# A change to a kernel

A Trainium2 kernel in Tile. Each change is traced through the code before it is run; then its result is given, and at the end why.

## The inputs

From the reference program:

~~~python
D_MODEL = 1024
BATCH = 1
SEQ = 256
DEPTH = 1
SSD_EXPAND = 2
SSD_D_INNER = SSD_EXPAND * D_MODEL
SSD_HEAD_DIM = 64
SSD_HEADS = SSD_D_INNER // SSD_HEAD_DIM
SSD_GROUPS = 4
SSD_HEADS_PER_GROUP = SSD_HEADS // SSD_GROUPS
SSD_STATE = 128
SSD_CONV = 4
SSD_CHUNK = 128
SSD_CONV_CH = SSD_D_INNER + 2 * SSD_GROUPS * SSD_STATE
SSD_DT_MIN = 0.001
SSD_DT_MAX = 0.1
DA_HEAD_DIM = 64
DA_HEADS = D_MODEL // (2 * DA_HEAD_DIM)
DA_V_DIM = 2 * DA_HEAD_DIM
DA_WIDTH = DA_HEADS * 2 * DA_HEAD_DIM
Q_BLOCK = 128
N_BRANCH = 2
D_FF = 2816
EPS = 1e-6
IN_SIZES = [SSD_D_INNER, SSD_CONV_CH, SSD_HEADS, DA_WIDTH, DA_WIDTH, DA_WIDTH, N_BRANCH * D_MODEL]
D_IN_PROJ = sum(IN_SIZES)
IN_SPLITS = np.cumsum(IN_SIZES)[:-1].tolist()
kernel_name = "hybrid_ssd_diffattn_macaron_block"
~~~

The reference program's inputs, by name, type and shape:

~~~text
x: float32 [1, 256, 1024]
ffn1_pre_g: float32 [1, 1024]
ffn1_w_gate: float32 [1, 1024, 2816]
ffn1_w_up: float32 [1, 1024, 2816]
ffn1_w_down: float32 [1, 2816, 1024]
ffn1_post_g: float32 [1, 1024]
mix_pre_g: float32 [1, 1024]
w_in: float32 [1, 1024, 10272]
gate_b: float32 [1, 2048]
ssd_conv_w: float32 [1, 4, 3072]
ssd_conv_b: float32 [1, 3072]
ssd_dt_bias: float32 [1, 32]
ssd_A_log: float32 [1, 32]
ssd_D: float32 [1, 32]
ssd_norm_g: float32 [1, 2048]
ssd_w_branch: float32 [1, 2048, 1024]
da_lambda_q1: float32 [1, 64]
da_lambda_k1: float32 [1, 64]
da_lambda_q2: float32 [1, 64]
da_lambda_k2: float32 [1, 64]
da_subln_g: float32 [1, 128]
da_w_branch: float32 [1, 1024, 1024]
w_out: float32 [1, 1024, 1024]
mix_post_g: float32 [1, 1024]
ffn2_pre_g: float32 [1, 1024]
ffn2_w_gate: float32 [1, 1024, 2816]
ffn2_w_up: float32 [1, 1024, 2816]
ffn2_w_down: float32 [1, 2816, 1024]
ffn2_post_g: float32 [1, 1024]
~~~

## The kernel

This version passes the check below. Parts that the changes do not touch are left out, as marked.

~~~python
from contextlib import ExitStack
import concourse.bass as bass
import concourse.tile as tile
from concourse import mybir
from concourse._compat import with_exitstack
F32 = mybir.dt.float32
F32R = mybir.dt.float32r
AF = mybir.ActivationFunctionType
ALU = mybir.AluOpType
AX = mybir.AxisListType
SILU = "silu_and_others"
EXP_LN = "natural_log_exp_and_others"
SIGMOID = "sigmoid_and_others"
P = 128
T = 256
D = 1024
FF = 2816
KD = D // P
EPS = 1e-6
H_SSD = 32
H_ATT = 8
NEG = -1e30
K4_BUFS = 29
K3_BUFS = 4
K2_BUFS = 7
RAW_BUFS = 3
H_PAD, ACS_PAD = 32, 0
AHEAD = 3
WARM = 5
FILL = 2
TAIL = 3
BG_US = 3.15
QK_US = 2.4
GATE_US = 1.75
SSD_US = 1.55
DOWN = {"f1": "q1 p q2 p q3 ppp", "f2": "q1 p q2 p q3 ppp"}
FIRST, LAST = (1, 2, 3, 5, 7, 6, 4), (1, 6, 7, 2, 5, 3, 4)
BREAK, STOP = object(), object()
@with_exitstack
def tile_hybrid_layer(ctx: ExitStack, tc: tile.TileContext, x, ffn1_pre_g, ffn1_w_gate, ffn1_w_up,
                      ffn1_w_down, ffn1_post_g, mix_pre_g, w_in, gate_b, ssd_conv_w, ssd_conv_b,
                      ssd_dt_bias, ssd_A_log, ssd_D, ssd_norm_g, ssd_w_branch, da_lambda_q1,
                      da_lambda_k1, da_lambda_q2, da_lambda_k2, da_subln_g, da_w_branch, w_out,
                      mix_post_g, ffn2_pre_g, ffn2_w_gate, ffn2_w_up, ffn2_w_down, ffn2_post_g, out):
    nc = tc.nc
    const = ctx.enter_context(tc.tile_pool(name="const", bufs=1))
    sb = ctx.enter_context(tc.tile_pool(name="sb", bufs=1))
    ps = ctx.enter_context(tc.tile_pool(name="ps", bufs=1, space=bass.MemoryType.PSUM))
    dram = ctx.enter_context(tc.tile_pool(name="dram", bufs=1, space=bass.MemoryType.DRAM))
    def k4(shape, name, dt=F32):
        return sb.tile(shape, dt, tag="k4", name=name, bufs=K4_BUFS)
    def k3(shape, name, dt=F32):
        return sb.tile(shape, dt, tag="k3", name=name, bufs=K3_BUFS)
    def k2(shape, name, dt=F32):
        return sb.tile(shape, dt, tag="k2", name=name, bufs=K2_BUFS)
    def jk(shape, name):
        return sb.tile(shape, F32, tag="jk", name=name, bufs=2)
    def tiny(n, name):
        return sb.tile([P, n], F32, tag=f"tiny{n}", name=name, bufs=16 if n <= 2 else 10)
    def pj(name):
        return ps.tile([P, 512], F32, tag="pj", name=name, bufs=3)
    def pjt(name):
        return pj(name).rearrange("p (m t) -> p m t", m=2)
    def bg(shape, name):
        return ps.tile(shape, F32, tag="bg", name=name, bufs=5)
    class Quad:
        PLAIN = {1: 0, 5: 1, 2: 2, 3: 3}
        def __init__(self, i, w, k0, products):
            self.i, self.w, self.k0, self.sums, self.products = i, w, k0, {}, products
            self.uses = [[p for p in products if p in (1, 6)], [5], [p for p in products if p in (2, 4)], [3]]
        def quarter(self, n, p):
            self.uses[n].remove(p)
            return raws[self.i + n // 2][:, :, (n % 2) * 512:(n % 2 + 1) * 512]
        def of_dram(self, k, c):
            return self.w[self.k0 + k * T:self.k0 + (k + 1) * T, c * 512:(c + 1) * 512].rearrange(
                "(j p) c -> p j c", p=P)
        def added(self):
            nc.gpsimd.dma_start(raws[self.i][:, :, 512:], self.of_dram(0, 0), accum_op=ALU.add)
            t = self.sums[7] = k4([P, 2, 512], f"wt{self.i}7")
            nc.sync.dma_start(t, self.of_dram(0, 1))
            nc.gpsimd.dma_start(t, self.of_dram(1, 1), accum_op=ALU.add)
        def give_back(self):
            for j in range(2):
                if raws[self.i + j] is not None and not self.uses[2 * j] and not self.uses[2 * j + 1]:
                    raws[self.i + j] = None
                    load_to(self.i + j + 1 + RAW_BUFS)
        def sum_of(self, p):
            if p not in self.sums:
                n, m = {6: (0, 7), 4: (2, 6)}[p]
                m = self.sum_of(m)
                t = k4([P, 2, 512], f"wt{self.i}{p}")
                nc.vector.tensor_tensor(t, self.quarter(n, p), m, ALU.add)
                self.sums[p] = t
            return self.sums[p]
        def split(self, p):
            load_to(self.i + 2)
            hi = k4([P, 2, 512], f"wqh{self.i}{p}", F32R)
            src = self.quarter(self.PLAIN[p], p) if p in self.PLAIN else self.sum_of(p)
            nc.scalar.copy(hi, src)
            for later in self.products[self.products.index(p) + 1:][:1]:
                if later in (4, 6):
                    self.sum_of(later)
            lo = k4([P, 2, 512], f"wql{self.i}{p}", F32R)
            nc.vector.tensor_sub(lo, src, hi.bitcast(F32))
            self.give_back()
            return lambda kt: hi[:, kt, :], lambda kt: lo[:, kt, :]
    chunks, units, quads = [], [], {}
    def chunk(src, shape):
        units.append((len(chunks), None))
        chunks.append((src, shape))
    def t_chunk(w, k0, c0):
        chunk(w[k0:k0 + D, c0:c0 + T].rearrange("(j p) c -> p j c", p=P), [P, KD, T])
    def s_chunk(w, k0, c0):
        chunk(w[k0:k0 + 512, c0:c0 + 512].rearrange("(j p) c -> p j c", p=P), [P, 4, 512])
    def n_chunk(w, k0):
        chunk(w[k0:k0 + 2 * P, :].rearrange("(j p) c -> p j c", p=P), [P, 2, D])
    def quad(w, k0, products):
        n = len(units)
        for k in (k0, k0 + 2 * P):
            n_chunk(w, k)
        del units[n:]
        q = quads[len(chunks) - 2] = Quad(len(chunks) - 2, w, k0, products)
        units.extend((q, p) for p in products)
    down, QUADS = {}, {}
    for tag, plan in DOWN.items():
        QUADS[tag] = [int(c) for c in plan if c.isdigit()]
        rest = [j for j in range(FF // T) if j // 2 not in QUADS[tag]]
# ... lines 128 to 135 left out
    def ffn_chunks(tag, wg, wu, wd):
        for w in (wg, wu):
            for k0 in (0, 512):
                s_chunk(w[0], k0, 0)
        for j in range(2, FF // T):
            t_chunk(wg[0], 0, j * T)
            t_chunk(wu[0], 0, j * T)
        for kind, j in down[tag]:
            if kind == "q":
                quad(wd[0], j * 2 * T, LAST if j == QUADS[tag][-1] else FIRST)
            else:
                n_chunk(wd[0], j * T)
    ffn_chunks("f1", ffn1_w_gate, ffn1_w_up, ffn1_w_down)
    for c in range(2):
        for k0 in (0, 512):
# ... lines 151 to 169 left out
    for c in range(4):
        n_chunk(w_out[0], c * 2 * P)
    ffn_chunks("f2", ffn2_w_gate, ffn2_w_up, ffn2_w_down)
    raws, splits = [], []
    normed = {"lo": None, "cast": None}
    last_wlo = [None]
    def behind(m, what):
        if normed[what] is not None:
            tc.add_manual_dep(m.ins, normed[what].name, order, reason="behind a norm")
        return m
    taken = [0]
    def load_to(n):
        while len(raws) < min(n, len(chunks)):
            i = len(raws)
            src, shape = chunks[i]
            r = sb.tile(shape, F32, tag="raw", name=f"raw{i}", bufs=RAW_BUFS)
            nj = shape[1] // 4 if i == 0 else shape[1] // 2 if i < 4 else shape[1]
            for j in range(0, shape[1], nj):
                nc.sync.dma_start(r[:, j:j + nj, :], src[:, j:j + nj, :])
            raws.append(r)
            if i in quads:
                quads[i].added()
    def split_steps(ahead=True):
        i, _ = units[len(splits)]
        load_to(i + 1)
# ... lines 195 to 216 left out
    def split_to(n):
        while len(splits) < min(n, len(units)):
            of, p = units[len(splits)]
            if p is not None:
                splits.append(of.split(p))
                continue
            for _ in split_steps():
                pass
    def ahead_of(i, n):
        n *= 4
        while n > 0 and i < len(units):
            n -= 4 if units[i][1] is None else 1
            i += 1
        return i
    def take(ahead=AHEAD):
        i = taken[0]
        taken[0] += 1
        split_to(ahead_of(i, ahead))
        (of, p), w = units[i], splits[i]
        splits[i] = None
        if p is not None:
            return w
        his, los = w
        nj = chunks[of][1][1] // 2
        return (lambda j: his[j // nj][:, j % nj, :], lambda j: los[j // nj][:, j % nj, :])
    def split(hi, lo, src):
        nc.scalar.copy(hi, src)
        nc.vector.tensor_sub(lo, src, hi.bitcast(F32))
    def mm_t(acc, w, act, k0=0, first=True, last=True, ks=range(KD)):
        (wh, wl), (ah, al, _) = w, act
        acc = acc if isinstance(acc, list) else [acc[:, m, :] for m in range(2)]
        for m in range(2):
            cs = slice(m * P, (m + 1) * P)
            for j in ks:
                nc.tensor.matmul(acc[m], wh(j)[:, cs], ah(k0 + j), start=first and j == ks[0], stop=False)
                nc.tensor.matmul(acc[m], wh(j)[:, cs], al(k0 + j), start=False, stop=False)
            for j in ks:
                nc.tensor.matmul(acc[m], wl(j)[:, cs], ah(k0 + j), start=False, stop=last and j == ks[-1])
    def mm_w(dst, name, w, act, scale=None):
        (wh, wl), (ah, _, ahl) = w, act
        for m in range(2):
            acc = pj(f"{name}{m}")
            cs = slice(m * P, (m + 1) * P)
            for j in range(KD):
                if j:
                    nc.tensor.matmul(acc[:, :T], wl(j)[:, cs], ah(j), start=False, stop=False)
                nc.tensor.matmul(acc, wh(j)[:, cs], ahl(j), start=j == 0, stop=j == KD - 1)
                if not j:
                    nc.tensor.matmul(acc[:, :T], wl(j)[:, cs], ah(j), start=False, stop=False)
            if scale is None:
                nc.scalar.copy(dst[:, m, :], acc[:, T:])
                nc.vector.tensor_tensor(dst[:, m, :], acc[:, :T], dst[:, m, :], ALU.add)
# ... lines 269 to 271 left out
    def mm_nat(acc, w, act, k0, first, last, late):
        (wh, wl), (ah, al) = w, act
        pairs = [(ah, wh), (al, wh), (ah, wl)] if late == "w" else [(ah, wh), (ah, wl), (al, wh)]
        terms = [(p, j) for j in range(4) for p in pairs[:2]] if late == "w" else \
            [(p, j) for p in pairs[:2] for j in range(4)]
        terms += [(pairs[2], j) for j in range(4)]
        for i, ((a, b), j) in enumerate(terms):
            nc.tensor.matmul(acc, a(k0 + j), b(j), start=first and i == 0, stop=last and i == 11)
    def mm_both(accs, w, acts, k0, first, last, between={}):
        wh, wl = w
        his = [[(b, a, wh, j) for b in range(2) for a in acts[b]] for j in range(4)]
        los = [[(b, acts[b][0], wl, j) for b in range(2)] for j in range(4)]
        terms = his[0] + his[1] + los[0] + his[2] + los[1] + his[3] + los[2] + los[3]
        for i, (b, x_, w_, j) in enumerate(terms):
            nc.tensor.matmul(accs[b], x_(k0 + j), w_(j), start=first and j == 0 and w_ is wh and x_ is acts[b][0],
                             stop=last and j == 3 and w_ is wl)
            if i + 1 in between:
                between[i + 1]()
    act_since, act_fence, act_last, unit_done = [], [None], [None], {}
    order = mybir.DependencyInfo(mybir.DependencyClass.NoSync, mybir.DependencyReason.DATA)
    def act_table(name):
        f = nc.scalar.preload_act_table_set(name)
        for prev in act_since:
            tc.add_manual_dep(f.ins, prev, order, reason="activation table")
        act_since.clear()
        act_fence[0] = f.ins.name
    def act(*args, **kw):
        a = nc.scalar.activation(*args, **kw)
        if act_fence[0] is not None:
            tc.add_manual_dep(a.ins, act_fence[0], order, reason="activation table")
        act_since.append(a.ins.name)
        act_last[0] = a.ins
    order_of, ordered = [ExitStack()], [False]
    def own_order(*engines):
        if not ordered[0]:
            order_of[0].enter_context(tc.manual_schedule(engines=set(engines)))
            ordered[0] = True
    def free_order():
        order_of[0].close()
        ordered[0] = False
    PE, ACT, DVE, SP = (e.engine for e in (nc.tensor, nc.scalar, nc.vector, nc.sync))
    own_order(PE, ACT, DVE, SP)
    stage_a = const.tile([P, P], F32, name="stage_a")
    stage_b = const.tile([P, P], F32, name="stage_b")
    stage_f = const.tile([KD, P + H_PAD], F32, name="stage_f")[:, :P]
    nc.scalar.dma_start(stage_f, ffn1_pre_g[0].rearrange("(c p) -> c p", p=P))
    h = const.tile([P, 2, D], F32, name="h")
# ... lines 319 to 325 left out
    zeros = const.tile([P, P], F32, name="zeros")
    nc.vector.memset(zeros, 0.0)
    ident = const.tile([P, P], F32, name="ident")
# ... lines 329 to 331 left out
    small = const.tile([P, 2], F32, name="small")
# ... lines 333 to 335 left out
    ones = const.tile([P, P], F32, name="ones")
    nc.gpsimd.memset(ones, 1.0)
    pw = pj("warm")[:, :P]
    def warm(n):
        for i in range(n):
            nc.tensor.matmul(pw, zeros, zeros, start=True, stop=True)
    warm(WARM)
    cols_f = const.tile([P, KD], F32, name="cols_f")
# ... lines 344 to 346 left out
    cols_a = const.tile([P, P], F32, name="cols_a")
    col, gain_rows = {}, []
    row = 0
    for name, v in (("mx", mix_pre_g), ("f2", ffn2_pre_g),
                    ("ng", ssd_norm_g), ("cb", ssd_conv_b), ("sg", da_subln_g)):
        n = v.shape[1] // P
# ... lines 353 to 357 left out
    def new_u(tag):
        for i in range(2):
            uT[i] = sb.tile([P, 4, 2, T], F32R, tag="u8", name=f"u{i}_{tag}", bufs=2)
    act_u = (lambda j: uT[j // 4][:, j % 4, 0, :], lambda j: uT[j // 4][:, j % 4, 1, :],
             lambda j: uT[j // 4][:, j % 4, :, :])
    uh, ul, _ = act_u
    def sum_sq(ss, src, fold, name):
        junk = jk([P, 512], name)[:, :src.shape[1]]
        nc.scalar.activation(junk, src, AF.Square, scale=(fold / D) ** 0.5, accum_out=ss)
    def rstd_of(ss, fold, name):
        r = tiny(1, name)
        nc.gpsimd.tensor_scalar(r, ss[:, 0:1], ss[:, 1:2], fold * EPS, ALU.add, ALU.add)
        f = nc.gpsimd.tensor_tensor(r, r, nhalf, ALU.pow)
        last_pool[0] = f.ins
        return r
    last_pool, last_unit = [None], [None]
    def transposed(b, q, src, name):
        pu = bg([P, 4, P], f"pu_{name}{b}{q}")
        for i in range(4):
            nc.tensor.transpose(pu[:, i, :], src[:, i * P:(i + 1) * P], ident)
        return pu
    def gained(pu, q, g, hi, lo):
        for i in range(4):
            nc.scalar.activation(hi[:, i, :], pu[:, i, :], AF.Identity, scale=g(q * 4 + i))
        for i in range(4):
            nc.vector.scalar_tensor_tensor(lo[:, i, :], pu[:, i, :], g(q * 4 + i), hi[:, i, :].bitcast(F32),
                                           ALU.mult, ALU.subtract)
    def turn(b, q, src, g, to, name):
        pu = transposed(b, q, src, name)
        gained(pu, q, g, *to(q))
        return pu
    def in_u(b):
        bs = slice(b * P, (b + 1) * P)
        return lambda q: (uT[q][:, :, 0, bs], uT[q][:, :, 1, bs])
    def of_block(to):
        parts = [to(q) for q in range(2)]
        return lambda j: parts[j // 4][0][:, j % 4, :], lambda j: parts[j // 4][1][:, j % 4, :]
    def square(ss, b, q, tag, eng=None):
        src = h[:, b, halves[q]]
        if eng is nc.vector:
            nc.vector.scalar_tensor_tensor(jk([P, 512], f"sq_{tag}{b}{q}"), src, 1.0 / D, src, ALU.mult,
                                           ALU.mult, accum_out=ss[:, q:q + 1])
        else:
            sum_sq(ss[:, q:q + 1], src, 1.0, f"sq_{tag}{b}{q}")
    def rms(b, tag):
        ss = tiny(2, f"ss_{tag}{b}")
        for q in range(2):
            square(ss, b, q, tag)
        return rstd_of(ss, 1.0, f"r_{tag}{b}")
    def unit(b, q, r, tag, eng):
        un = k2([P, 512], f"un_{tag}{b}{q}")
        last_unit[0] = eng.tensor_scalar(un, h[:, b, halves[q]], r, None, ALU.mult).ins
        return un
    def diag(r, tag):
        dr = k2([P, P], f"dr_{tag}")
        last_pool[0] = nc.gpsimd.tensor_scalar(dr, ident, r, None, ALU.mult).ins
        return dr
    def on_rows(rb, dr, tag):
        nc.tensor.matmul(rb, ones, dr, start=True, stop=True)
        rbs = k2([P, P], f"rbs_{tag}")
        nc.scalar.copy(rbs, rb)
        return rbs
    def rescaled(pus, rbs, g, tag):
        out = []
        for q in range(2):
            us = k2([P, 4, P], f"us_{tag}{q}")
            for i in range(4):
                nc.vector.scalar_tensor_tensor(us[:, i, :], pus[q][:, i, :], g(q * 4 + i), rbs, ALU.mult,
                                               ALU.mult)
            out.append(us)
        return out
    def set_u(b, us):
        for q in range(2):
            split(*in_u(b)(q), us[q])
    def norm_half(n, b, q, acc, pg, fold, tag, cs=slice(0, 512)):
        if q == 0:
            n["ss"] = tiny(2, f"sp_{tag}{b}")
        sum_sq(n["ss"][:, q:q + 1], acc[:, cs], fold, f"jp_{tag}{b}{q}")
        if q == 0 and fold > 1.0:
            n["e"] = tiny(1, f"ep_{tag}{b}")
            nc.vector.tensor_scalar(n["e"], n["ss"][:, 0:1], fold * EPS, None, ALU.add)
        if ("og", q) not in n:
            n["og", q] = k2([P, 512], f"og_{tag}{b}{q}")
        n["mul"] = nc.vector.tensor_tensor(n["og", q][:, cs], acc[:, cs], pg[:, halves[q]][:, cs], ALU.mult).ins
    def norm_quarter(n, b, q, acc, pg, fold, tag, cs, after):
        ss, e = tiny(1, f"sq_{tag}{b}"), tiny(1, f"eq_{tag}{b}")
        sum_sq(ss, acc[:, cs], fold, f"jq_{tag}{b}{q}")
        n["og", q] = k2([P, 512], f"og_{tag}{b}{q}")
        m = nc.vector.tensor_tensor(n["og", q][:, cs], acc[:, cs], pg[:, halves[q]][:, cs], ALU.mult)
        tc.add_manual_dep(m.ins, after.ins.name, order, reason="behind the last products")
        nc.vector.tensor_scalar(e, ss, n["e"], None, ALU.add)
        n["e"] = e
    def rstd_act(ss, e, name):
        r = tiny(1, name)
        act(r, ss[:, 1:2], AF.Ln, bias=e)
        act(r, r, AF.Exp, scale=-0.5)
        return r
    def norm_end(n, b, fold, tag):
        if fold > 1.0:
            r = rstd_act(n["ss"], n["e"], f"rp_{tag}{b}")
            n["exp"] = act_last[0]
        else:
            r = rstd_of(n["ss"], fold, f"rp_{tag}{b}")
        for q in range(2):
            hq = h[:, b, halves[q]]
            n["h"] = nc.vector.scalar_tensor_tensor(hq, n["og", q], r, hq, ALU.mult, ALU.add).ins
    def load_gain(v, name):
        pg = k4([P, D], name)
        nc.gpsimd.dma_start(pg, v[0].partition_broadcast(P))
        return pg
    def mm_n(acc, acts, ready, turned, begun=lambda: None, pairs=None, begin=True, taken_all=lambda: None, norms=None,
             half=lambda b, q: None, quarters=(), tail=None):
        pairs = pairs or range(len(acts) // 2)
        n = len(pairs)
        held = []
        def one(i, w, parts, late=True, others=True, cs=slice(0, 512), to=None):
            wh, wl = w
            for kt in range(2):
                ah, al = acts[2 * pairs[i] + kt]
                for b, qs in parts:
                    ts = slice(b * P, (b + 1) * P)
                    for x_, w_ in ((ah, wh), (al, wh), (ah, wl)):
                        if not (late if kt == 1 and w_ is wl else others):
                            continue
                        for q in qs:
                            nc.tensor.matmul(acc[b][q][:, cs] if to is None else to, x_[:, ts],
                                             w_(kt)[:, halves[q]][:, cs],
                                             start=to is not None and kt == 0 and x_ is ah and w_ is wh or
                                             begin and i == 0 and kt == 0 and x_ is ah and w_ is wh,
                                             stop=i == n - 1 and kt == 1 and w_ is wl)
                if i == 0:
                    begun()
        for i in range(n):
            w = take(min(n - i, AHEAD))
            if i < n - TAIL:
                one(i, w, ((0, (0, 1)), (1, (0, 1))))
            else:
                held.append((i, w))
        taken_all()
        own_order(PE)
        for q in range(2):
            for i, w in held:
                one(i, w, ((0, (q,)),), late=not norms or q == 1 or i < n - 1)
                if norms and q == 1 and i == n - TAIL:
                    one(*held[-1], ((0, (0,)),), others=False)
                    half(0, 0)
            if not norms or q == 1:
                half(0, q)
        ready(0)
        split_to(ahead_of(taken[0], AHEAD - 2))
        if norms:
            normed["lo"] = norms[0]["h"]
        split_to(ahead_of(taken[0], AHEAD - 1))
        for q in range(2):
            for i, w in held:
                if q == 1 and i == n - TAIL:
                    turned()
                if quarters and q == 1 and i == n - 1:
                    for cs, to in zip(quarters, (None, tail)):
                        one(i, w, ((1, (q,)),), cs=cs, to=to)
                else:
                    one(i, w, ((1, (q,)),))
            half(1, q)
        if not norms:
            split_to(ahead_of(taken[0], AHEAD))
        ready(1)
        if norms:
            if len(splits) < len(units):
                steps = split_steps()
                normed["lo"] = norms[1]["mul"]
                next(steps)
                normed.update(lo=norms[1]["h"], cast=norms[1]["exp"])
                for _ in steps:
                    pass
            normed.update(unit_done)
    def sums_of(g, even, odd):
        bs = (slice(0, P), slice(P, T))
        v = k4([P, 4, 2, P], f"sv{g}")
        hi, lo = ((k3 if g < 3 else k4)([P, 3, 2, P], f"s{n}{g}", F32R) for n in "hl")
        more = k2([P, 2, 2, P], f"s4{g}", F32R)
        nc.vector.tensor_sub(v[:, 0], even[:, :, bs[1]], odd[:, :, bs[1]])
        nc.vector.tensor_sub(v[:, 2], even[:, :, bs[0]], even[:, :, bs[1]])
        nc.vector.tensor_sub(v[:, 1], v[:, 0], even[:, :, bs[0]])
        nc.vector.tensor_tensor(v[:, 3], odd[:, :, bs[0]], v[:, 1], ALU.add)
        split(hi, lo, v[:, 0:3])
        split(more[:, 0], more[:, 1], v[:, 3])
        return ([hi[:, i] for i in range(3)] + [more[:, 0]], [lo[:, i] for i in range(3)] + [more[:, 1]])
    def mm_quads(acts, sums, tag):
        bank = {p: bg([P, 512], f"acc_{tag}p{p}") for p in (2, 3, 5, 4, 8)}
        bank.update({p: pj(f"acc_{tag}p{p}") for p in (1, 6, 7)})
        acc = [[bank[2], bank[3]], [bank[4], bank[8]]]
        begun, n_quads = set(), max(n for n, (kind, j) in enumerate(down[tag]) if kind == "q") + 1
        of_quads = down[tag][:n_quads]
        def mm(p, x_, w_, last):
            nc.tensor.matmul(bank[p], x_, w_, start=p not in begun, stop=last and p in (1, 5, 6, 7))
            begun.add(p)
        for n, (kind, j) in enumerate(of_quads):
            last = n == n_quads - 1
            if kind == "p":
                wh, wl = take()
                for kt in range(2):
                    ah, al = acts[2 * j + kt]
                    for b in range(2):
                        ts = slice(b * P, (b + 1) * P)
                        for x_, w_ in ((ah, wh), (al, wh), (ah, wl)):
                            for q in range(2):
                                p = ((2, 3), (4, 8))[b][q]
                                mm(p, x_[:, ts], w_(kt)[:, halves[q]], False)
                continue
            sh, sl = sums[j]
            for p in LAST if last else FIRST:
                wh, wl = take()
                for kt in range(2):
                    if p in (1, 2, 4):
                        k, b = {1: (0, 0), 2: (2, 0), 4: (2, 1)}[p]
                        ah, al = (x_[:, b * P:(b + 1) * P] for x_ in acts[4 * j + k + kt])
                    else:
                        ah, al = (x_[{5: 0, 6: 1, 7: 2, 3: 3}[p]][:, kt, :] for x_ in (sh, sl))
                    for x_, w_ in ((ah, wh), (al, wh), (ah, wl)):
                        mm(p, x_, w_(kt), last and kt == 1 and w_ is wl)
            sums[j] = None
        p1, u2, u3, u4, c4 = (k2([P, 512], f"{n}_{tag}") for n in ("p1", "u2", "u3", "u4", "c4"))
        add = lambda o, a, b: nc.vector.tensor_tensor(o, a, b, ALU.add)
        def combine():
            nc.scalar.copy(p1, bank[1])
            m = add(u2, bank[6], p1)
            tc.add_manual_dep(m.ins, last_wlo[0].name, order, reason="behind the last chunk's weights")
            add(u3, bank[7], u2)
            nc.vector.tensor_sub(u4, bank[5], u2)
            nc.vector.tensor_sub(c4, bank[5], u3)
        return acc, [[p1, u4], [u3, c4]], combine, [j for kind, j in down[tag][n_quads:]]
    class Norm:
        def __init__(self, tag, g):
            self.tag, self.g, self.pus = tag, g, []
            new_u(tag)
            self.to0 = in_u(0)
            self.left = []
        def block0(self):
            for q in range(2):
                self.turn0(q)
            self.r0 = rms(0, self.tag)
        def turn0(self, q):
            self.pus.append(turn(0, q, h[:, 0, halves[q]], self.g, self.to0, self.tag))
        def unit1(self, scalar):
            if scalar:
                ss, e = tiny(2, f"ss_{self.tag}1"), tiny(1, f"e_{self.tag}1")
                square(ss, 1, 0, self.tag)
                nc.scalar.activation(e, ss[:, 0:1], AF.Identity, bias=eps_c)
                square(ss, 1, 1, self.tag)
                r = rstd_act(ss, e, f"r_{self.tag}1")
                unit_done["cast"] = act_last[0]
            else:
                r = rms(1, self.tag)
            self.un = [unit(1, q, r, self.tag, nc.vector) for q in range(2)]
            unit_done["lo"] = last_unit[0]
        def turn1(self, q):
            turn(1, q, self.un[q], self.g, in_u(1), self.tag)
        def products(self, evict, at):
# ... lines 616 to 618 left out
            for b in range(2):
                act = of_block(self.to0 if b == 0 else in_u(1))
                for i in range(2):
# ... lines 622 to 626 left out
                            f()
                    if b == 1:
                        evict(b, i, acc, None)
                    else:
                        self.left.append(lambda i=i, acc=acc: evict(0, i, acc, self.r0))
            free_order()
        def turns1(self):
            for q in range(2):
                self.turn1(q)
        def settle(self):
            for f in self.left:
                f()
            self.left.clear()
        def rescale(self):
            rbs = on_rows(bg([P, P], f"rb_{self.tag}"), diag(self.r0, self.tag), self.tag)
            set_u(0, rescaled(self.pus, rbs, self.g, self.tag))
    ov = out[0].rearrange("(b p) d -> p b d", p=P)
    def store(b):
        for q, eng in enumerate((nc.sync, nc.scalar)):
            eng.dma_start(ov[:, b, halves[q]], h[:, b, halves[q]])
    def ffn(post_v, tag, ready, turned, then, products):
        gu = []
        gh = k4([P, 4, T], f"gh_{tag}0", F32R)
        gl = k4([P, 4, T], f"gl_{tag}0", F32R)
        gu += [(gh[:, m, :], gl[:, m, :]) for m in range(4)]
        sgs = []
        def evict(b, i, acc, r):
            if i == 0:
                sgs.append(k2([P, 512], f"sg_{tag}b{b}"))
                act(sgs[b], acc, AF.Silu, scale=1.0 if r is None else r)
            elif r is None:
                nc.vector.tensor_tensor(sgs[b], acc, sgs[b], ALU.mult)
            else:
                nc.vector.scalar_tensor_tensor(sgs[b], acc, r, sgs[b], ALU.mult, ALU.mult)
        def back(b):
            bs = slice(b * P, (b + 1) * P)
            pt_ = bg([P, 4, P], f"pt_{tag}{b}")
            for m in range(4):
                nc.tensor.transpose(pt_[:, m, :], sgs[b][:, m * P:(m + 1) * P], ident)
            split(gh[:, :, bs], gl[:, :, bs], pt_)
        products(evict, back)
        back(1)
        del sgs
        then()
        sums = {}
        for j in range(2, FF // T):
            if j % 2 == 0:
                gh = k4([P, 4, T], f"gh_{tag}{j}", F32R)
                gl = k4([P, 4, T], f"gl_{tag}{j}", F32R)
            o = (j % 2) * 2
            gu += [(gh[:, o + m, :], gl[:, o + m, :]) for m in range(2)]
            sg = k2([P, 2, T], f"sg_{tag}{j}")
            mm_w(sg, f"pg_{tag}{j}", take(), act_u)
            act(sg, sg, AF.Silu)
            su = k2([P, 2, T], f"su_{tag}{j}")
            mm_w(su, f"pup_{tag}{j}", take(), act_u)
            nc.vector.tensor_tensor(sg, su, sg, ALU.mult)
            split(gh[:, o:o + 2, :], gl[:, o:o + 2, :], sg)
            if j // 2 in QUADS[tag]:
                if j % 2:
                    sums[j // 2] = sums_of(j // 2, even, sg)
                else:
                    even = sg
        act_table(EXP_LN)
        acc, rest, combine, pairs = mm_quads(gu, sums, tag)
        pg = load_gain(post_v, f"pg_{tag}")
        norms = [{}, {}]
        quarters = (slice(0, 256), slice(256, 512)) if tag == "f2" else ()
        tail = pj("tail")[:, :256] if quarters else None
        def half(b, q):
            parts = quarters if b == 1 and q == 1 and quarters else (slice(0, 512),)
            for cs in parts:
                behind(nc.vector.tensor_tensor(rest[b][q][:, cs], acc[b][q][:, cs], rest[b][q][:, cs], ALU.add), "lo")
            for cs in parts[:-1]:
                m = nc.vector.tensor_tensor(rest[b][q][:, parts[-1]], tail, rest[b][q][:, parts[-1]], ALU.add)
                norm_quarter(norms[b], b, q, rest[b][q], pg, 4.0, tag, cs, m)
            norm_half(norms[b], b, q, rest[b][q], pg, 4.0, tag, parts[-1])
        def done(b):
            norm_end(norms[b], b, 4.0, tag)
            ready(b)
        mm_n(acc, gu, done, turned, pairs=pairs, begin=False,
             taken_all=combine, norms=norms, half=half, quarters=quarters, tail=tail)
    new_u("f1")
    raw_u = [[k4([P, 4, 2, P], f"raw_u{b}{q}", F32R) for q in range(2)] for b in range(2)]
    raw_to = [lambda q, b=b: (raw_u[b][q][:, :, 0, :], raw_u[b][q][:, :, 1, :]) for b in range(2)]
    gain_f = lambda j: cols_f[:, j:j + 1]
    pus = [[None] * 2 for _ in range(2)]
    ss_f = [tiny(2, f"ss_f{b}") for b in range(2)]
    def raised(b, q):
        pus[b][q] = transposed(b, q, h[:, b, halves[q]], "f1")
    def raw(b, q):
        gained(pus[b][q], q, gain_f, *raw_to[b](q))
    square(ss_f[0], 0, 0, "f1", nc.vector)
    raised(0, 0)
    warm(1)
    raised(1, 0)
    warm(FILL)
    steps = split_steps(False)
    next(steps)
    raw(0, 0)
    raw(1, 0)
    for _ in steps:
        pass
    square(ss_f[1], 1, 0, "f1")
    load_to(1 + RAW_BUFS)
    def first_products(evict, back):
        acts = [of_block(to) for to in raw_to]
        acc = [[pj(f"pn_f1{b}0") for b in range(2)], None]
        mm_both(acc[0], take(1), acts, 0, True, False, {10: lambda: raised(0, 1), 14: lambda: raised(1, 1)})
        square(ss_f[0], 0, 1, "f1", nc.vector)
        r = [rstd_of(ss_f[0], 1.0, "r_f10")]
        dr = diag(r[0], "f10")
        raw(0, 1)
        raw(1, 1)
        rb = bg([P, 2, P], "rb_f1")
        rbs = []
        w = take(1)
        square(ss_f[1], 1, 1, "f1")
        r.append(rstd_of(ss_f[1], 1.0, "r_f11"))
        dr1 = diag(r[1], "f11")
        us = []
        def second():
            rbs.append(on_rows(rb[:, 0, :], dr, "f10"))
            us.append(rescaled(pus[0], rbs[0], gain_f, "f10"))
            ws.append(take(1))
        ws = []
        mm_both(acc[0], w, acts, 4, False, True,
                {8: second, 18: lambda: rbs.append(on_rows(rb[:, 1, :], dr1, "f11"))})
        w2, us = ws[0], us[0]
        set_u(0, us)
        acc[1] = [pj("pn_f101"), bg([P, 512], "pn_f111")]
        for b in range(2):
            evict(b, 0, acc[0][b], r[b])
        us = rescaled(pus[1], rbs[1], gain_f, "f11")
        mm_both(acc[1], w2, acts, 0, True, False)
        w = take(1)
        set_u(1, us)
        mm_both(acc[1], w, acts, 4, False, True)
        split_to(5)
        for b in range(2):
            evict(b, 1, acc[1][b], r[b])
        free_order()
        back(0)
    def gains():
        after_start.append(last_pool[0])
        with tc.issue_after(after_start[0]):
            for row, n, v in gain_rows:
                nc.gpsimd.dma_start(stage_a[row:row + n, :], v[0].rearrange("(c p) -> c p", p=P))
        pt = bg([P, P], "pt_cols")
        nc.tensor.transpose(pt[:, :n_a], stage_a[:n_a, :], ident[:n_a, :n_a])
        nc.vector.tensor_copy(cols_a[:, :n_a], pt[:, :n_a])
    after_start = []
    def next_norm(tag, name):
        g = lambda j: cols_a[:, col[name] + j:col[name] + j + 1]
        made = []
        def ready(b):
            if b == 0:
                made.append(Norm(tag, g))
            else:
                made[0].unit1(tag == "mx")
        return made, ready, lambda: made[0].block0()
    made, ready, turned = next_norm("mx", "mx")
    ffn(ffn1_post_g, "f1", ready, turned, gains, first_products)
    norm = made[0]
    late = tc.issue_after(after_start[0])
    late.__enter__()
    nc.gpsimd.dma_start(stage_b[:96, :], ssd_conv_w[0].rearrange("k (c p) -> (k c) p", p=P))
    dsk = const.tile([P, 2], F32, name="dsk")
# ... lines 795 to 797 left out
    cols_b = const.tile([P, 112], F32, name="cols_b")
# ... lines 799 to 801 left out
    m3 = const.tile([P, 3, P], F32, name="m3")
# ... lines 803 to 807 left out
    ones_r = const.tile([P, P], F32R, name="ones_r")
    nc.gpsimd.tensor_copy(ones_r, ones)
    after_m = const.tile([P, P], F32, name="after_m")
# ... lines 811 to 813 left out
    dneg = const.tile([P, 3 * P], F32, name="dneg")
    for o, n, off in ((0, P, 0), (P, T, P)):
        v = dneg[:, o:o + n]
        nc.gpsimd.iota(v, pattern=[[1, n]], base=-off, channel_multiplier=-1,
                       allow_small_or_imprecise_dtypes=True)
        nc.gpsimd.affine_select(out=v, in_=v, compare_op=ALU.is_ge, fill=NEG, base=off,
                                pattern=[[-1, n]], channel_multiplier=1)
    dtb = const.tile([P, H_SSD], F32, name="dtb")
    nc.gpsimd.dma_start(dtb, ssd_dt_bias[0].partition_broadcast(P))
    aexp = const.tile([P, H_SSD], F32, name="aexp")
    nc.gpsimd.dma_start(aexp, ssd_A_log[0].partition_broadcast(P))
    lv = const.tile([P, 4, 64], F32, name="lv")
# ... lines 826 to 829 left out
    def evict_v(b, c, acc, r):
        if r is None:
            nc.scalar.copy(vt[c][:, b, :], acc)
        else:
            nc.scalar.activation(vt[c][:, b, :], acc, AF.Identity, scale=r)
# ... lines 835 to 837 left out
    g8 = const.tile([P, 1], F32, name="g8")
    nc.vector.tensor_scalar(g8, cols_a[:, col["sg"]:col["sg"] + 1], 0.8, None, ALU.mult)
    pdt = pj("pdt")[:, :T]
    for jj in range(2):
        for a in (uh, ul):
            for i in range(4):
                k = i * 2 + jj
                nc.tensor.matmul(pdt[i * H_SSD:(i + 1) * H_SSD, :], wdt[:, k, :], a(k).bitcast(F32),
                                 start=jj == 0 and a is uh, stop=jj == 1 and a is ul)
    dtT = k2([P, T], "dtT")
    nc.scalar.copy(dtT, pdt)
# ... lines 849 to 852 left out
    dx = const.tile(shp, F32, name="dx")
    nc.vector.tensor_reduce(dx, ptd.rearrange("p b (i h) -> p b h i", i=4), AX.X, ALU.add)
    nc.vector.tensor_tensor(dx, dx, dtb.unsqueeze(1).to_broadcast(shp), ALU.add)
    e = const.tile(shp, F32, name="dte")
    w2 = const.tile(shp, F32, name="dtw2")
    pol = const.tile(shp, F32, name="dtp")
    dt = const.tile(shp, F32, name="dt")
    lp = const.tile([P, 2, 64], F32, name="lp")
    lvv = lv.rearrange("p (a b) d -> p a b d", b=2)
    tc.keep_in_program_order(nc.vector.tensor_tensor(lp, lvv[:, :, 0, :], lvv[:, :, 1, :], ALU.mult))
    ld = const.tile([P, 2], F32, name="ld")
    nc.vector.tensor_reduce(ld, lp, AX.X, ALU.add)
    act(ld, ld, AF.Exp)
    nlam = const.tile([P, 1], F32, name="nlam")
# ... lines 867 to 882 left out
    av = const.tile(shp, F32, name="av")
    nc.vector.scalar_tensor_tensor(av, dt, -1.0, aexp.unsqueeze(1).to_broadcast(shp), ALU.mult, ALU.mult)
    cw = lambda k, c: cols_b[:, k * 24 + c:k * 24 + c + 1]
    def conv(acc, c0, dst):
        for m in range(2):
            c = c0 + m
            nc.scalar.activation(dst[:, m, :], acc[:, m, :], AF.Identity, scale=cw(3, c),
                                 bias=cols_a[:, col["cb"] + c:col["cb"] + c + 1])
            for s in (1, 2, 3):
                nc.vector.scalar_tensor_tensor(dst[:, m, s:], acc[:, m, :T - s], cw(3 - s, c), dst[:, m, s:],
                                               ALU.mult, ALU.add)
        act(dst, dst, AF.Silu)
    acs = const.tile([P, 3 * H_SSD + ACS_PAD], F32, name="acs")[:, :3 * H_SSD].rearrange("p (a h) -> p a h", a=3)
    acd = dram.tile([H_SSD, T], F32, name="acd")
    def cumulated():
        pac = bg([P, 512], "pac")
        for b in range(2):
            nc.tensor.matmul(pac[:H_SSD, b * P:(b + 1) * P], av[:, b, :], tri, start=True, stop=True)
        nc.tensor.matmul(pac[:, 256:288], tri, av[:, 0, :], start=True, stop=True)
        nc.tensor.matmul(pac[:, 288:320], tri, av[:, 1, :], start=True, stop=True)
        nc.tensor.matmul(pac[:, 320:352], after_m, av[:, 0, :], start=True, stop=True)
        acT = k2([H_SSD, T], "acT")
        nc.scalar.activation(acT, pac[:H_SSD, :T], AF.Copy, scale=-1.0)
        nc.scalar.copy(acs, pac[:, 256:352].rearrange("p (a h) -> p a h", a=3))
        nc.gpsimd.dma_start(acd, acT)
# ... lines 908 to 910 left out
        acc = k2([P, 2, T], f"bc{i}")
# ... lines 912 to 918 left out
    def cb_work():
        for g in range(4):
            pc = bg([P, 3 * P], f"pcb{g}")
            nc.tensor.matmul(pc[:, P:], bT[:, g, :P], cT[:, g, :], start=True, stop=True)
            nc.tensor.matmul(pc[:, :P], bT[:, g, P:], cT[:, g, P:], start=True, stop=True)
            nc.vector.tensor_tensor(cbm[g], pc, m3.rearrange("p a b -> p (a b)"), ALU.mult)
            yield 0.5
# ... lines 926 to 929 left out
    def ssd_work(groups):
        for g in groups:
            X = k4([P, 2, 512], f"X{g}")
# ... lines 933 to 942 left out
            for hf in range(2):
# ... lines 944 to 946 left out
                for pr in range(2):
                    E = k3([P, 2, 3 * P], f"E{g}{hf}{pr}")
# ... lines 949 to 961 left out
            for c in (3, 2, 1, 0):
                for keys in range(2):
                    for i in range(2):
# ... lines 965 to 968 left out
                        if last is not None:
                            tc.add_manual_dep(m.ins, last.ins.name, order, reason="together")
# ... lines 971 to 976 left out
    def ssd_norm(groups):
# ... lines 978 to 1006 left out
        while todo or under_way:
            if todo and len(under_way) < 2:
                under_way.append(todo.pop(0))
            for w in list(under_way):
                us = next(w, None)
                if us is None:
                    under_way.remove(w)
                else:
# ... lines 1015 to 1020 left out
    class Head:
        def __init__(self, hd, pair):
            self.hd, self.pair = hd, pair
        def scores(self):
            hd = self.hd
            qh = qT[hd // 4][:, hd % 4, :]
            kh = kT[hd // 4][:, hd % 4, :]
            self.psc = [bg([P, 3 * P], f"psc{hd}{m}") for m in range(2)]
            for m, psc in enumerate(self.psc):
                ms = slice(m * 64, (m + 1) * 64)
                nc.tensor.matmul(psc[:, :P], qh[ms, :P], kh[ms, :P], start=True, stop=True)
                nc.tensor.matmul(psc[:, P:], qh[ms, P:], kh[ms, :], start=True, stop=True)
        def softmax(self):
            hd = self.hd
# ... lines 1035 to 1038 left out
            nmv = nm.rearrange("p (m b) -> p m b", b=3)
            nc.vector.tensor_reduce(nm, s.rearrange("p m (b k) -> p (m b) k", k=P), AX.X, ALU.max, negate=True)
            nc.vector.tensor_tensor(nmv[:, :, 1], nmv[:, :, 1], nmv[:, :, 2], ALU.min)
            sm = tiny(4, f"sm{hd}")
# ... lines 1043 to 1047 left out
        def combine(self):
            s, smv = self.s, self.smv
            c = tiny(2, f"c{self.hd}")
            nc.vector.reciprocal(c, smv[:, 1, :])
            nc.vector.scalar_tensor_tensor(c, c, nlam, smv[:, 0, :], ALU.mult, ALU.mult)
            nc.vector.scalar_tensor_tensor(self.pair.eps[:, self.hd % 2, :], smv[:, 0, :], EPS, smv[:, 0, :],
                                           ALU.mult, ALU.mult)
            for qb in range(2):
                s0 = s[:, 0, blk[qb]]
                nc.vector.scalar_tensor_tensor(s0, s[:, 1, blk[qb]], c[:, qb:qb + 1], s0, ALU.mult, ALU.add)
        def turn(self):
            pa = bg([P, 3 * P], f"pa{self.hd}")
            for i3 in range(3):
                nc.tensor.transpose(pa[:, i3 * P:(i3 + 1) * P], self.s[:, 0, i3 * P:(i3 + 1) * P], ident)
            self.aT = k2([P, 3 * P], f"aT{self.hd}")
            nc.scalar.copy(self.aT, pa)
            self.s = None
        def values(self):
            i, aT = self.hd % 2, self.aT
            if i == 0:
                self.pair.po = bg([P, 2, 2, P], f"po{self.hd // 2}")
            po = self.pair.po
            hs = slice((self.hd % 4) * P, (self.hd % 4 + 1) * P)
            vh = vt[self.hd // 4]
            nc.tensor.matmul(po[:, i, 0, :], aT[:, :P], vh[:, 0, hs], start=True, stop=True)
            nc.tensor.matmul(po[:, i, 1, :], aT[:, P:T], vh[:, 0, hs], start=True, stop=False)
            nc.tensor.matmul(po[:, i, 1, :], aT[:, T:], vh[:, 1, hs], start=False, stop=True)
    class Pair:
        def __init__(self, hp):
            self.hp = hp
            self.eps = tiny(4, f"eps{hp}").rearrange("p (i b) -> p i b", b=2)
        def norm(self):
            po = self.po.rearrange("p i b e -> p (i b) e")
            self.o = k2([P, 4, P], f"o{self.hp}")
            nc.scalar.activation(self.o, po, AF.Square)
            r = tiny(4, f"ro{self.hp}")
            nc.vector.tensor_reduce(r, self.o, AX.X, ALU.add)
            nc.vector.scalar_tensor_tensor(r, r, 1.0 / P, self.eps.rearrange("p i b -> p (i b)"), ALU.mult,
                                           ALU.add)
            act(r, r, AF.Ln)
            act(r, r, AF.Exp, scale=-0.5)
            nc.vector.tensor_tensor(self.o, po, r.unsqueeze(2).to_broadcast([P, 4, P]), ALU.mult)
        def turn(self):
# ... lines 1091 to 1097 left out
            elif hp == 2:
                o8 = sb.tile([P, 4, 2, T], F32R, tag="u8", name="o8", bufs=2)
# ... lines 1100 to 1107 left out
    def att_work():
        pairs = [Pair(hp) for hp in range(H_ATT // 2)]
        heads = [Head(hd, pairs[hd // 2]) for hd in range(H_ATT)]
        for n in range(H_ATT // 2 + 2):
            here, old = heads[2 * n:2 * n + 2], heads[2 * n - 2:2 * n] if n else []
# ... lines 1113 to 1117 left out
            for head in old:
                head.turn()
            if old and opens:
                opens.pop()()
            for head in here:
# ... lines 1123 to 1125 left out
            if old:
                for head in old:
                    head.values()
                pairs[n - 1].norm()
                yield 1.8
                if n == H_ATT // 2:
                    yield BREAK
            if n >= 2:
                pairs[n - 2].turn()
                yield 0.8
    class Background:
        def __init__(self):
            self.q, self.due = [], 0.0
        def add(self, g):
            self.q.append(g)
        def run(self, us):
            self.due += us
            while self.due > 0 and self.q:
                step = next(self.q[0], STOP)
                if step is STOP:
                    self.q.pop(0)
                elif step is BREAK:
                    if us < 10 ** 6:
                        break
# ... lines 1150 to 1153 left out
        def drain(self):
            self.run(10 ** 6)
# ... lines 1156 to 1188 left out
    own_order(PE)
    def natural(name, n, hi, lo, evict, us, then=lambda: None):
        accs = [pj(f"{name}{b}") for b in range(2)]
        for i in range(n):
            w = take()
            for b in range(2):
                bs = slice(b * P, (b + 1) * P)
                mm_nat(accs[b], w, (lambda k: hi(k)[:, bs], lambda k: lo(k)[:, bs]), i * 4, i == 0, i == n - 1, "u")
                if i == n - 1:
                    evict(b, accs[b])
                back.run(us)
            if i == 0:
                then()
    def open_gates():
        act_table(SIGMOID)
        for t in gt[0] + gt[1]:
            act(t, t, AF.Sigmoid)
        act_table(EXP_LN)
# ... lines 1207 to 1213 left out
            def gate(b, acc):
                nc.vector.tensor_tensor(gt[half][b][:, halves[q]], acc, gb[:, halves[q]], ALU.add)
            natural(f"pgt{half}{q}", 2, uh, ul, gate, GATE_US)
    opens.append(open_gates)
    while yl[3] is None:
        back.run(0.1)
    for q in range(2):
        def gated(b, acc):
            t = gt[0][b][:, halves[q]]
            nc.vector.tensor_tensor(t, acc, t, ALU.mult)
        natural(f"pws{q}", 4, lambda j: yh[j // 4][:, j % 4, :], lambda j: yl[j // 4][:, j % 4, :], gated, SSD_US)
    yh = yl = None
    while turned_pairs[0] < 2:
        back.run(0.1)
    mg, merges = [], []
    def turn_merged(n):
        for q, b, t, mh, ml in merges[:n]:
            pt = bg([P, 4, P], f"pmg{q}{b}")
            for m in range(4):
                nc.tensor.transpose(pt[:, m, :], t[:, m * P:(m + 1) * P], ident)
            bs = slice(b * P, (b + 1) * P)
            split(mh[:, :, bs], ml[:, :, bs], pt)
        del merges[:n]
    def attended():
        back.drain()
        act_table(SILU)
    for q in range(2):
# ... lines 1241 to 1243 left out
        def merge(b, acc):
            t0, t1 = gt[0][b][:, halves[q]], gt[1][b][:, halves[q]]
            nc.vector.tensor_tensor(t1, acc, t1, ALU.mult)
            nc.vector.tensor_tensor(t1, t1, t0, ALU.add)
            merges.append((q, b, t1, mh, ml))
        natural(f"pwd{q}", 2, lambda j: oh[j // 4][:, j % 4, :], lambda j: ol[j // 4][:, j % 4, :], merge,
                SSD_US if q == 0 else 0.0, (attended, lambda: turn_merged(2))[q])
    pg = load_gain(mix_post_g, "pg_mx")
    acc = [[bg([P, 512], f"acc_mx{b}{q}") for q in range(2)] for b in range(2)]
    made, ready, turned = next_norm("f2", "f2")
    def mixed(b):
        n = {}
        for q in range(2):
            norm_half(n, b, q, acc[b][q], pg, 1.0, "mxp")
        norm_end(n, b, 1.0, "mxp")
        ready(b)
    mm_n(acc, mg, mixed, turned, lambda: turn_merged(1))
    norm = made[0]
    ffn(ffn2_post_g, "f2", store, lambda: None, lambda: None, lambda evict, back: norm.products(
        evict, {3: [norm.turns1], 5: [norm.settle, norm.rescale], 7: [lambda: back(0)]}))
    free_order()
_INS = ['x', 'ffn1_pre_g', 'ffn1_w_gate', 'ffn1_w_up', 'ffn1_w_down', 'ffn1_post_g', 'mix_pre_g', 'w_in',
# ... lines 1266 to 1269 left out
_OUTS = [((1, 256, 1024), 'float32')]
def kernel(**inputs):
# ... lines 1272 to 1275 left out
    from concourse.bass_utils import run_bass_kernel_spmd as _run
    nc = _bacc.Bacc("TRN2", target_bir_lowering=False, num_devices=1)
    arrays, args = {}, []
    for name in _INS:
        a = _np.ascontiguousarray(inputs[name])
        arrays[f"in_{name}_dram"] = a
        args.append(nc.dram_tensor(f"in_{name}_dram", a.shape, _mybir.dt.from_np(a.dtype), kind="ExternalInput").ap())
    for i, (shape, dtype) in enumerate(_OUTS):
        dt = _mybir.dt.from_np(_np.dtype(dtype))
        args.append(nc.dram_tensor(f"out_{i}_dram", shape, dt, kind="ExternalOutput").ap())
# ... lines 1286 to 1291 left out
~~~

## The check

Each version is built for the chip and then run in the instruction-level simulator with its race detector on. The run must end, and the outputs must be finite and agree with the reference within bounds. A version can fail by a data race, a semaphore race, a deadlock, NaN or inf, wrong values, a read of memory that it has not written, or a refusal by the build. The simulator fills memory that was never written with NaN and refuses most reads of bytes that still belong to an earlier tile. Tile gives a tile its slot at its first write; tiles of one tag take their slots in the order in which the code first writes them, while other ready work may be reordered; a deadlock over slots is found when the kernel is built. The race detector takes semaphore waits and drains, with what follows from them, as order. Queue order serves between TensorE's matmuls and transposes, except in the row-tile case below; on another engine it does not order a compute instruction's write after an earlier compute instruction's read, whatever the distance. It also counts as data races, when nothing orders them, two engines on one PSUM bank and 32-partition quadrant, reads included; two matmuls from different row tiles of one tiling mode into one bank and quadrant; and two Pool instructions in which different Q7 cores both read or both write the same 16 partitions, the cores being counted from each operand's start partition. A wait on an engine's compute instruction covers its earlier compute instructions. Most reads of SBUF or PSUM bytes last written under another tensor's name are refused, padding included.

## Change 1, to the kernel above

~~~diff
--- before.py
+++ after.py
@@ -33,7 +33,7 @@
 QK_US = 2.4
 GATE_US = 1.75
 SSD_US = 1.55
-DOWN = {"f1": "q1 p q2 p q3 ppp", "f2": "q1 p q2 p q3 ppp"}
+DOWN = {"f1": "q1 q2 q3 q4 ppp", "f2": "q1 q2 q3 q4 ppp"}
 FIRST, LAST = (1, 2, 3, 5, 7, 6, 4), (1, 6, 7, 2, 5, 3, 4)
 BREAK, STOP = object(), object()
 @with_exitstack
~~~

### Trace

1. The diff has one hunk, the `DOWN` table. Both plans go from `q1 p q2 p q3 ppp` to `q1 q2 q3 q4 ppp`. It touches the chunk and unit lists, `QUADS`, `sums`, tags k4, k3, k2 and raw, and the PSUM banks made in `mm_quads`.

2. Parsing. `QUADS[tag]` becomes [1, 2, 3, 4]. FF // T is 11, so `rest` keeps j with j//2 outside 1..4, which is [0, 1, 10]. The plan has three `p`, so the counts match (before: five and five). The lines that pair `p` with `rest` are left out. Quad 4 reads weight rows 2048 to 2559 of 2816. Its `acts[4 * j + k + kt]` is 16..19 of 22 entries. Indices are legal.

3. `sums_of(4, ...)`: `(k3 if g < 3 else k4)` sends g = 4 to k4, whose slots are 4 KiB against a 3 KiB tile. k3 still serves g = 1, 2 with four tiles. The pool sizes are constants, so SBUF does not grow.

4. Does k2 (7 slots) deadlock? At j = 9, live tiles are s41, s42, s43, sg8, sg9, su9: six. su9 is freed by the product into sg9 before s44 is first written. At j = 10: four `more` tiles, sg10 and su10, six. In `combine` five tiles join at most s44, whose quad 4 products need none of them. This closes.

5. Does k4 (29 slots) deadlock? Before the quads, gh/gl for 0, 2, 4, 6, 8 hold 10 and sums 3 and 4 hold 4. With wg10, wu10 and eight product pairs the request exceeds 29. But wg10 and wu10 are freed by their matmuls, and quad 1's product 1 needs only gh2/gl2 and its own pair, so it runs before gh10 is written; `free_order()` has been called. The minimum to advance is about 16 persistent tiles, up to 5 `wt` tiles and 2 for the next product: 23. No cycle shows, though `split_steps` is partly left out.

6. Raw tiles with adjacent quads: `split(7)` precomputes sum 6, which empties `uses[0]`, and `uses[1]` is empty since `split(5)`, so raw i is given back and raw i+3 loads. `split(6)` computes sum 4 and frees raw i+1, which loads raw i+4. Three slots suffice.

7. Which matmul begins each bank? `bank` holds 2, 3, 5, 4, 8 in bg and 1, 6, 7 in pj. `mm` uses `start=p not in begun`. FIRST and LAST name 1 to 7 only. Bank 8 is named in one place, the `p` branch: `p = ((2, 3), (4, 8))[b][q]`. Now `n_quads` is the last q's index plus 1, so 4, and `of_quads` is q1 q2 q3 q4. The `p` branch never runs. Before, n_quads was 5 and two `p` entries began bank 8.

8. Is bank 8 begun later? `acc = [[bank[2], bank[3]], [bank[4], bank[8]]]` goes to `mm_n(..., begin=False, ...)`. There start is `to is not None and ... or begin and ...`. For f1 `to` is None and `begin` False, so every matmul into `acc[1][1]` has start=False, the first one (b = 1, q = 1, i = 0) included. Banks 2, 3 and 4 were begun by products 2, 3 and 4; only 8 was not.

9. What does that first matmul meet? Without `first_mm`, the Trainium skill's PSUM page says a matmul adds where the written bit is set and overwrites where it is clear; nothing clears it between tiles. The bg tag has five slots, all live at once earlier in f1: four `pu_f1` tiles and `rb_f1`. fp32 transposes and start=True matmuls set bits there, and `pn_f111`, `pt_f1` tiles and `pt_cols` came after. The slot given to bank 8 thus carries set bits over bytes last written under another tile's name. The add reads those bytes. Where the simulator refuses such a read, that is the failure; otherwise the sum is contaminated in h for rows 128-255, columns 512-1023.

10. f2 independently: with `quarters`, the last q = 1 weights of the final i go partly to `tail`, while i = 0 and 1 still write all of `acc[1][1]` with start=False. The same unstarted accumulation recurs there. `half` then reads both quarters of it.

11. Remaining: `rest`/`combine` use p1, u2, u3, u4, c4 from banks 1, 5, 6, 7, all begun in q1 and closed in LAST. `pairs` = [0, 1, 10] has length 3 = TAIL, as before. No new unordered access appears.

12. Weighing: bank 8 loses its only start on every schedule, first in f1's `mm_n`. The accumulation reads stale bytes of an earlier bg tile. The forecast is a refused read of another tile's data, with wrong values as the alternative and a slot deadlock at build less likely.

Verdict before the run: it reads memory that it has not written, or goes out of bounds (chance of passing: 3 in 100).

### Result

The version read memory that it had not written, or went out of bounds.

~~~text
RuntimeError: Attempt to read data for psum tensor acc_f1p8_1435 (id: 55) accessed memory that's potentially conflicting with
  - acc_f1p2_1431 (line 65, id: 51)
~~~

## Trying a fix

Step 8 found it: `acc_f1p8_1435` (id 55) is bank 8, whose first matmul has start=False. The message adds that its bytes potentially conflict with those of `acc_f1p2_1431` (id 51). The first matmul in `mm_n` must begin the bank, in f2 too, while begun sums stay.

~~~diff
--- before.py
+++ after.py
@@ -466,5 +466,6 @@
         nc.gpsimd.dma_start(pg, v[0].partition_broadcast(P))
         return pg
-    def mm_n(acc, acts, ready, turned, begun=lambda: None, pairs=None, begin=True, taken_all=lambda: None, norms=None,
+    def mm_n(acc, acts, ready, turned, begun=lambda: None, pairs=None,
+             begin=((0, 0), (0, 1), (1, 0), (1, 1)), taken_all=lambda: None, norms=None,
              half=lambda b, q: None, quarters=(), tail=None):
         pairs = pairs or range(len(acts) // 2)
@@ -484,5 +485,5 @@
                                              w_(kt)[:, halves[q]][:, cs],
                                              start=to is not None and kt == 0 and x_ is ah and w_ is wh or
-                                             begin and i == 0 and kt == 0 and x_ is ah and w_ is wh,
+                                             (b, q) in begin and i == 0 and kt == 0 and x_ is ah and w_ is wh,
                                              stop=i == n - 1 and kt == 1 and w_ is wl)
                 if i == 0:
@@ -586,5 +587,6 @@
             nc.vector.tensor_sub(u4, bank[5], u2)
             nc.vector.tensor_sub(c4, bank[5], u3)
-        return acc, [[p1, u4], [u3, c4]], combine, [j for kind, j in down[tag][n_quads:]]
+        fresh = [] if 8 in begun else [(1, 1)]
+        return acc, [[p1, u4], [u3, c4]], combine, [j for kind, j in down[tag][n_quads:]], fresh
     class Norm:
         def __init__(self, tag, g):
@@ -689,5 +691,5 @@
                     even = sg
         act_table(EXP_LN)
-        acc, rest, combine, pairs = mm_quads(gu, sums, tag)
+        acc, rest, combine, pairs, fresh = mm_quads(gu, sums, tag)
         pg = load_gain(post_v, f"pg_{tag}")
         norms = [{}, {}]
@@ -705,5 +707,5 @@
             norm_end(norms[b], b, 4.0, tag)
             ready(b)
-        mm_n(acc, gu, done, turned, pairs=pairs, begin=False,
+        mm_n(acc, gu, done, turned, pairs=pairs, begin=fresh,
              taken_all=combine, norms=norms, half=half, quarters=quarters, tail=tail)
     new_u("f1")
~~~

Exactly one matmul per ffn, for b = 1, q = 1, i = 0, kt = 0, now starts bank 8 over all 512 columns; the quarters come only at i = 2. Banks 2, 3 and 4 keep their sums, and the mixer call still begins all four. No tile is added, and the failing version already passed its slot build. What remains is a hidden race or a looser sum from the fourth quad, both less likely than a pass. Chance of passing: 87 in 100.

The patched version passed the check.

The run confirms that beginning `acc[1][1]` in `mm_n` ends the refused read and that no second fault stood behind it in this check; the patched version was not run on a chip. The patch cures the fault, adds no ordering and keeps the plan `q1 q2 q3 q4 ppp`. `fresh` serves f1 and f2 alike, but no run tested either alone, nor the case in which `fresh` is empty.

## Why change 1 failed

A matmul that adds needs a sum that was begun, or a bank set to zero, before it; this kernel begins each sum with a start flag. In the passing kernel the first of the two `p` entries that stood before `q3` gave bank 8 its start in `mm_quads`, so `begin=False` was then right for all four banks.

On a chip (not run), by the Trainium skill's PSUM page, a matmul without `first_mm` adds where earlier matmuls left the bits set, here likely over product 2's old sums.

The trace in hindsight. The forecast was right, and steps 7 and 8 decided it. One side claim is false: step 9 confines the contamination to columns 512-1023, but `norm_end` scales both halves of a row by one `r` made from both halves' sums of squares, so all columns of rows 128-255 would be wrong.

Step 9 traced only tiles before `mm_quads` and overlooked `turned()`, which in f1 makes two `bg` tiles before bank 8's first write. Likely they take the fifth slot and product 5's, and bank 8 gets product 2's, which fits the message.

Step 6 describes `FIRST` alone: in quad 4 `LAST` makes sum 6 at `split(1)` and sum 4 at `split(3)`. Step 5's "runs before gh10 is written" was a guess about scheduling, with `split_steps` partly left out; the failing version got past the build and the patched version passed, so no slot deadlock exists. Step 10's f2 instance is the same fault, and `fresh` mends it too.

To carry over. When a plan string decides which loop branch runs, list for each PSUM accumulator what begins it under the new plan, be it a matmul with the start flag or a bank set to zero first, and check any later consumer that is told not to begin.
